# A change to a kernel

A Trainium2 kernel in raw Bass. Each change is traced through the code before it is run; then its result is given, and at the end why.

## The inputs

From the reference program:

~~~python
D_MODEL = 1024
BATCH = 1
SEQ = 512
DEPTH = 2
CTX_LEN = 256
GRID_W = 64
BLOCK = 128
WINDOW = 128
ROPE_BASE = 10000.0
EPS = 1e-6
N_MOD = 6
D_FF = 4 * D_MODEL
A_HEADS = 4
A_HEAD_DIM = D_MODEL // 8
A_WIDTH = A_HEADS * A_HEAD_DIM
A_GATES = 4 * A_HEADS
B_HEADS = 8
B_KV_HEADS = 2
B_HEAD_DIM = D_MODEL // 16
B_WIDTH = B_HEADS * B_HEAD_DIM
B_KV_WIDTH = B_KV_HEADS * B_HEAD_DIM
AB_IN = 4 * A_WIDTH + A_GATES + B_WIDTH + 2 * B_KV_WIDTH
AB_OUT = A_WIDTH + B_WIDTH
C_HEADS = 8
C_KV_HEADS = 2
C_HEAD_DIM = D_MODEL // 8
C_WIDTH = C_HEADS * C_HEAD_DIM
C_KV_WIDTH = C_KV_HEADS * C_HEAD_DIM
C_IN = C_WIDTH + 2 * C_KV_WIDTH
D_MIX = D_MODEL
HEAD_DIM = 64
A_WIDTH_2 = A_HEADS * HEAD_DIM
A_CHUNK = 128
B_DK = 64
B_DV = 64
B_WIDTH_2 = B_HEADS * B_DV
B_CONV = 4
B_CHUNK = 64
C_HEADS_2 = 4
C_DK = 32
C_DV = 64
C_KEY = C_HEADS_2 * C_DK
C_WIDTH_2 = C_HEADS_2 * C_DV
C_RANK = 16
C_TAU = 16.0
C_CHUNK = 64
D_FF_2 = 2816
ALPHA = (2.0 * DEPTH) ** 0.25
EPS_2 = 1e-5
def setup_inputs(seed=0):
    out = dict(first_inputs(seed))
    for name, value in second_inputs(seed + 1).items():
        if name != "x":
            out[name + "_2"] = value
    return out
def setup_inputs(seed=0):
    import zlib
    import numpy as np
    out = dict(_drawn_inputs(seed))
    spreads = {}
    factors = {'norm1_g': 3.129,
     'mlstm_norm_g': 8.0,
     'swa_q_norm_g': 8.0,
     'swa_k_norm_g': 8.0,
     'swa_sink': 8.0,
     'c_q_norm_g': 8.0,
     'c_k_norm_g': 8.0,
     'sgu_ln_g_2': 8.0,
     'sgu_ln_b_2': 57.543,
     'sgu_b_2': 3.502,
     'gdn_norm_g_2': 2.838,
     'gla_gate_b_2': 8.0,
     'gla_norm_g_2': 5.131}
    for name, (base, spread) in spreads.items():
        noise = np.random.default_rng([zlib.crc32(name.encode()), seed]).standard_normal(out[name].shape)
        drawn = base * np.exp(spread * noise) if base else spread * noise
        out[name] = __import__('jax').numpy.asarray(drawn.astype(out[name].dtype))
    for name, factor in factors.items():
        out[name] = (out[name] * factor).astype(out[name].dtype)
    return out
~~~

## The kernel

This version passes the check below. Parts that the changes do not touch are left out, as marked.

~~~python
from contextlib import ExitStack
import numpy as np
import concourse.bass as bass
from concourse import mybir
F32 = mybir.dt.float32
F32R = mybir.dt.float32r
ALU = mybir.AluOpType
ACT = mybir.ActivationFunctionType
AX = mybir.AxisListType.X
P = 128
D = 1024
KD = D // P
CTX = 256
SEQ = 512
TOK = CTX + SEQ
# ... lines 16 to 23 left out
ALL = [(0, 384), (384, 768)]
LAT = [(256, 768)]
# ... lines 26 to 28 left out
VECS = [("c", 8), ("c_ctx", 8), ("ada_b", 96), ("norm1_g", 16), ("norm2_g", 16), ("mlstm_g", 4),
# ... lines 30 to 32 left out
        ("gla_gb", 2), ("gla_g", 2), ("eps1", 1), ("eps2", 1), ("epsl", 1), ("one", 1)]
VOFF = {}
_o = 0
for _n, _w in VECS:
    VOFF[_n] = (_o, _w)
# ... lines 38 to 44 stand in the diff
def offsets(names):
    at, out = 0, {}
    for name, cols in names:
        out[name] = at
        at += cols
    return out, at
SHARED_AT, N_SHARED = offsets(SHARED)
FIRST_AT, N_FIRST = offsets(FIRST)
SECOND_AT, N_SECOND = offsets(SECOND)
def consts():
    r, c = np.arange(P)[:, None], np.arange(P)[None, :]
    a = {}
    a["ident"] = (r == c)
    a["ones"] = np.ones((P, P))
    a["blk64"] = (r // 64 == c // 64)
# ... lines 60 to 66 stand in the diff
    a["m_ge"] = (c >= r)
    for name, base, heads in (("self", 0, 4), ("selb", 32, 4), ("sel", 0, 8)):
        a[name] = np.concatenate([np.broadcast_to(r == base + h, (P, P)) for h in range(heads)], 1)
    a["selp"] = np.concatenate([(r == 2 * p + c // 64) for p in range(4)], 1)
    a["m_gla"] = (c >= r) & (c // 64 == r // 64)
    a["bd_gla"] = (r // 32 == np.arange(256)[None, :] // 64)
    t = np.arange(512)[None, :]
    a["rs128"] = np.broadcast_to(t % 128 != 0, (P, 512))
# ... lines 75 to 80 stand in the diff
    row, col = (t // 64).astype(np.float32), (t % 64).astype(np.float32)
    pairs = head_dim // 4
    inv = (np.float32(10000.0) ** (-np.arange(pairs, dtype=np.float32) / np.float32(pairs))).astype(np.float32)
    ang = np.concatenate([inv[:, None] * row[None], inv[:, None] * col[None]], 0)
    reps = P // ang.shape[0]
    return np.tile(np.cos(ang), (reps, 1)).astype(np.float32), np.tile(np.sin(ang), (reps, 1)).astype(np.float32)
def ftiles(w, cols, kt=KD):
    return [(w, k, c, P) for c in range(cols[0], cols[1], P) for k in range(kt)]
def down_tiles(w, rows):
    return [(w, k, c, P) for c in range(0, D, P) for k in range(rows[0], rows[1])]
def lead(w, cols, tiles):
    return ttiles(w, (cols[0], cols[0] + tiles * P)) + ftiles(w, (cols[0] + tiles * P, cols[1]))
# ... lines 93 to 102 left out
def ttiles(w, cols, kt=KD):
    return [(w, k, c, P) for k in range(kt) for c in range(cols[0], cols[1], P)]
# ... lines 105 to 107 left out
def stream():
    s = []
    for c in range(0, ADA_FIRST * P, 512):
        s += ttiles("ada0", (c, c + 512))
    s += lead("ab", (0, 1024), 3) + ftiles("ab", (1536, 2048)) + ftiles("ab", (2064, 2576)) + ftiles("ab", (2576, 2704))
# ... lines 113 to 119 stand in the diff
            if f is None:
                w = f"in{l}"
                s += lead(w, (0, 512), 4) + ftiles(w, (512, 2048)) + ftiles(w, (2048, 2560))
                s += ftiles(f"gates{l}", (0, P)) + ftiles(w, (2576, 2832)) + ftiles(w, (3088, 3344))
                s += ttiles(w, (2832, 3088)) + lead(f"out{l}", (0, D), 4)
# ... lines 125 to 130 left out
class Signal:
    def __init__(self, sem):
        self.sem = sem
        self.seen = {}
    def at(self, who, k):
        return self.seen.get(who, 0) + k + 1
    def advance(self, who, n):
        self.seen[who] = self.seen.get(who, 0) + n
    def next(self, who, step=1):
        self.seen[who] = self.seen.get(who, 0) + step
        return self.seen[who]
class Out:
    def __init__(self, bank, ready, who, freed, reuse):
        self.bank, self.ready, self.who, self.freed, self.reuse = bank, ready, who, freed, reuse
# ... lines 145 to 147 left out
        self.first = 0
# ... lines 149 to 155 left out
def program(nc, xT_d, vec_d, shared_d, first_d, second_d, gup_d, sguw_d, sgub_d, crow_d, ada_d, w_d, out_d):
    with ExitStack() as ctx:
        def sb(name, cols):
            return ctx.enter_context(nc.sbuf_tensor(name, [P, cols], F32))
        def signal(name):
            return Signal(ctx.enter_context(nc.semaphore(name)))
# ... lines 162 to 166 left out
        X, H = XH[:, 0:KD, :], XH[:, KD:2 * KD, :]
        H_r = nc.alloc_sbuf_tensor_at("H_r", [P, KD, TOK], F32R, offset=nc.sbuf_base - KD * TOK * 4)
        ring, ring_lo = with_rounded("ring", [P, RING, SLAB, P])
        ring_hi = ctx.enter_context(nc.sbuf_tensor("ring_hi", [P, RING, SLAB, P], F32R))
        ARENA = 24608
# ... lines 172 to 178 stand in the diff
        small = sb("small", 160)
        PS = ctx.enter_context(nc.psum_tensor("PS", [P, 8, 512], F32))
        def V(name, i=0, n=1):
            return vec[:, VOFF[name][0] + i:VOFF[name][0] + i + n]
        def C(name, i=0, n=P):
            if name in SHARED_AT:
                return con[:, SHARED_AT[name] + i:SHARED_AT[name] + i + n]
            at = FIRST_AT[name] if name in FIRST_AT else SECOND_AT[name]
            return con2[:, at + i:at + i + n]
        def area(at, *dims, of=arena):
            n = int(np.prod(dims))
            assert at + n <= ARENA, (at, n)
            a = of[:, at:at + n]
            if len(dims) == 2:
                return a.rearrange("p (a b) -> p a b", a=dims[0])
            if len(dims) == 3:
                return a.rearrange("p (a b c) -> p a b c", a=dims[0], b=dims[1])
            return a
        vec_loaded = signal("vectors_loaded")
        loaded = signal("inputs_loaded")
        rope_loaded = signal("rope_loaded")
# ... lines 200 to 207 left out
        evac = {"act": signal("evacuated_by_act"), "dve": signal("evacuated_by_dve")}
# ... lines 209 to 211 left out
        dve_step = signal("dve_step")
# ... lines 213 to 226 left out
        def a_link(act, ins):
            ins.then_inc(act_step.sem, 1)
            act.wait_ge(act_step.sem, act_step.next("act"))
        def v_link(dve, ins):
            ins.then_inc(dve_step.sem, 1)
            dve.wait_ge(dve_step.sem, dve_step.next("dve"))
        def end_stage(eng, who):
            eng.drain().then_inc(stage.sem, 1)
            eng.wait_ge(stage.sem, stage.next(who, 3))
# ... lines 236 to 259 left out
        def high_up_to(act, slab):
            while Splits.high < min(slab, N_SLABS):
                n = Splits.high
                act.wait_ge(slab_loaded[n % RING].sem, 16 * (n // RING + 1))
                nc.scalar.activation(ring_hi[:, n % RING, :, :], ring[:, n % RING, :, :], ACT.Copy).then_inc(hi_ready.sem, 1)
# ... lines 265 to 277 left out
        def first_mean_pe(pe):
            pe.wait_ge(part_sum.sem, part_sum.next("pe"))
            pe.matmul(PS[:, 1, :], C("ones"), scratch[:], start=True, stop=True).then_inc(first_mean.sem, 1)
        def row_sums_pe(pe, t):
            if t["sums"] == "mean":
# ... lines 283 to 288 left out
                pe.wait_ge(evac["dve"].sem, o.freed)
                pe.matmul(PS[:, 1, :], C("ones"), X[:, t["m"], lo:hi], start=False, stop=True).then_inc(sum_ready.sem, 1)
                pe.wait_ge(tile_sq.sem, tile_sq.next("pe", KD))
                pe.matmul(PS[:, 0, :], C("ones"), sq_buf(t, t["m"], lo, hi), start=False, stop=True).then_inc(sum_ready.sem, 1)
# ... lines 293 to 297 left out
            for i, (lo, hi) in enumerate(t["segs"]):
                pe.wait_ge(tile_sq.sem, tile_sq.at("pe", (KD - 1) * n + i))
                pe.matmul(PS[:, i, 0:hi - lo], C("ones"), sq_buf(t, t["m"], lo, hi), start=False, stop=True).then_inc(sum_ready.sem, 1)
            tile_acc.advance("pe", (KD - 2) * n)
            tile_sq.advance("pe", KD * n)
        def squares_act(act, t):
# ... lines 304 to 306 left out
            if t["sums"] == "mean":
                for k in range(KD - 2) if m == KD - 3 else range(m, m + 1) if m >= KD - 2 else ():
                    act.wait_ge(mean_used.sem, mean_used.next("act"))
                    buf = sq_buf(t, k, *t["segs"][0])
                    nc.scalar.activation(buf, buf, ACT.Square).then_inc(tile_sq.sem, 1)
                return
            for o, (lo, hi) in zip(t["outs"], t["segs"]):
                act.wait_ge(evac["dve"].sem, o.freed)
                nc.scalar.activation(sq_buf(t, m, lo, hi), X[:, m, lo:hi], ACT.Square).then_inc(tile_sq.sem, 1)
# ... lines 316 to 327 left out
        def sums_ahead_dve(dve, t):
# ... lines 329 to 333 left out
            if m == KD - 3:
# ... lines 335 to 337 left out
                nc.vector.tensor_scalar(mean[:], PS[:, 1, :], 2.0 / D, None, ALU.mult).then_inc(first_used.sem, 1)
# ... lines 339 to 343 left out
        def sums_dve(dve, t):
# ... lines 345 to 348 left out
            dve.wait_ge(evac["dve"].sem, o.freed)
# ... lines 350 to 364 left out
        def gemm_pe(pe, tiles):
            at = 0
            while at < len(tiles):
                unit = tiles[at:at + tiles[at].get("together", 1)]
                at += len(unit)
                for o in [o for t in unit for o in t["outs"]]:
                    if o.reuse:
# ... lines 372 to 377 stand in the diff
                        pe.wait_ge(unit[0]["input_ready"][0].sem, unit[0]["input_ready"][1][k])
                    for t in unit:
                        w_hi, w_lo, last_of_slab = split_tiles(pe, t["n"])
                        for o, (lo, hi) in zip(t["outs"], t["segs"]):
                            x_hi, x_lo = t["rhs"](k, lo, hi)
# ... lines 383 to 387 left out
                                    ins = pe.matmul(PS[:, o.bank, 0:t["n"] * P], x, w.rearrange("p a b -> p (a b)"), **flags)
                            if k == kt - 1:
                                ins.then_inc(mm_done.sem, 1)
                        if last_of_slab:
                            if k == kt - 1:
# ... lines 393 to 398 stand in the diff
            tiles[0]["together"] = n
            for t in tiles[:n]:
                t["last_slab"] = tiles[n - 1]["last_slab"]
            return tiles
        ada_loaded = [signal(f"ada_half_loaded{i}") for i in range(ADA_SLOTS)]
# ... lines 404 to 439 left out
        def gain(l, s, n):
# ... lines 441 to 448 left out
        def gemm_evac(eng, who, tiles):
            for i, t in enumerate(tiles + [dict(late=None), dict(late=None)]):
                if who == "act" and i >= 2 and tiles[i - 2]["late"]:
                    tiles[i - 2]["late"](eng)
                if i >= len(tiles):
                    continue
                if who == "act":
# ... lines 456 to 461 stand in the diff
                    split_up_to(eng, t["last_slab"] + 3)
                    for n in t.get("ada_sum", []):
# ... lines 464 to 469 stand in the diff
                    if o.who == who:
                        eng.wait_ge(mm_done.sem, o.ready)
                        width = hi - lo if t["mode"] == "F" else t["n"] * P
                        t["ev"](eng, PS[:, o.bank, 0:width], lo, hi).then_inc(evac[who].sem, 1)
# ... lines 474 to 477 left out
        banks = Banks()
# ... lines 479 to 483 left out
        def ftile(rhs, segs, who, ev, kt=KD, post=None, late=None):
            return dict(mode="F", n=1, kt=kt, segs=segs, rhs=rhs, ev=ev, post=post, late=late, outs=[banks.take(who) for _ in segs],
                        last_slab=planned(kt))
        def ttile(rhs, toks, n, who, ev):
            return dict(mode="T", n=n, kt=KD, segs=[(P * t, P * t + P) for t in toks], rhs=rhs, ev=ev, post=None, late=None,
                        outs=[banks.take(who) for _ in toks], last_slab=planned(KD * n))
        XHI = area(18464, KD, TOK, of=arena_r)
        XHI2 = area(20480, KD, SEQ, of=arena_r)
        def x_h(k, lo, hi):
# ... lines 493 to 512 left out
        def split_dve(src, second, segs):
            def fn(dve):
                for k in range(KD):
                    for lo, hi in segs:
                        split_input(dve, src, second, k, lo, hi)
                    split_ahead(dve, k, 3)
            return fn
        def copy_act(dst, scale=1.0):
# ... lines 521 to 526 stand in the diff
            return ev
        def copy_dve(dst):
            def ev(eng, ps, lo, hi):
                return nc.vector.tensor_copy(dst(lo, hi), ps)
            return ev
        def rows_dve_to(pieces, first):
            def ev(eng, ps, lo, hi):
                for dst, at, n in pieces:
                    ins = nc.vector.tensor_copy(dst[0:n, lo - first:hi - first], ps[at:at + n])
                return ins
# ... lines 537 to 558 left out
        def inverse_roots(act, segs, eps, centred):
# ... lines 560 to 564 left out
            def power(i):
                r = root(i)[:, 0:segs[i][1] - segs[i][0]]
                nc.scalar.activation(r, r, ACT.Exp, scale=-0.5).then_inc(std_ready.sem, 1)
# ... lines 568 to 581 left out
        def first_squares_act(act, segs):
            for k in range(KD):
                if k % 3 == 0:
                    fetch_slab(act, ACT_SLABS[k // 3])
                for lo, hi in segs:
                    nc.scalar.activation(tmp_sq[:, k, lo:hi], X[:, k, lo:hi], ACT.Square).then_inc(sq_ready.sem, 1)
            nc.scalar.activation(small[:, 159:160], V("one"), ACT.Ln)
        def first_sums_pe(pe, segs):
            for i, (lo, hi) in enumerate(segs):
                pe.wait_ge(first_acc.sem, first_acc.at("pe", (KD - 2) * len(segs) + i))
                pe.matmul(PS[:, i, 0:hi - lo], C("ones"), tmp_sq[:, 0, lo:hi], start=True, stop=True).then_inc(sum_ready.sem, 1)
# ... lines 593 to 647 left out
        def modulate(l, n):
            def affine(act, k, lo, hi):
                for s, a, b in streams(lo, hi):
                    ins = nc.scalar.activation(H[:, k, a:b], H[:, k, a:b], ACT.Identity,
                                               bias=mods[:, l, s, 24 * n + k:24 * n + k + 1], scale=amul[:, l, s, n, k:k + 1])
                return ins
            return affine
        def layer_norm_affine(name, l):
            def affine(act, k, lo, hi):
                return nc.scalar.activation(X[:, k, lo:hi], H[:, k, lo:hi], ACT.Identity, bias=V(name + "_b", 8 * l + k),
                                            scale=V(name + "_g", 8 * l + k))
# ... lines 659 to 662 left out
        def ada_act(act):
# ... lines 664 to 667 left out
            nc.scalar.activation(cs[:, :, 1], V("c_ctx", 0, 8), ACT.Silu).then_inc(silu_c.sem, 1)
# ... lines 669 to 672 left out
            for i in range(N_ADA):
                act.wait_ge(ada_out.sem, i + 1)
                nc.scalar.activation(ada_rows[0:2, 512 * i:512 * i + 512], PS[0:2, 2 + i, :], ACT.Copy).then_inc(ada_row.sem, 1)
        def later_loads(act):
# ... lines 677 to 679 left out
            act.dma_start(con2[:, 0:FIRST_AT["cos128"]], first_d[:, 0:FIRST_AT["cos128"]]).then_inc(first_loaded.sem, 16)
# ... lines 681 to 704 left out
        def ada_dve(dve):
# ... lines 706 to 709 left out
            dve.wait_ge(std_ready.sem, std_ready.next("dve", len(ALL)))
# ... lines 711 to 721 left out
        HSQ, HRS = 4, 8
        def head_norm(items, at):
            sq = [area(at + 512 * i, 512) for i in range(HSQ)]
# ... lines 725 to 728 left out
            def act_fn(act):
                for g in range(0, len(items), per):
                    group = range(g, min(g + per, len(items)))
                    for i in group:
                        if i >= HSQ:
                            act.wait_ge(hn_sum.sem, hn_sum.at("act", i - HSQ))
                        nc.scalar.activation(sq[i % HSQ][:, 0:width(items[i])], items[i][0], ACT.Square).then_inc(hn_sq.sem, 1)
                    for i in group:
                        act.wait_ge(hn_sum.sem, hn_sum.at("act", i))
                        if i >= HRS:
                            act.wait_ge(hn_done.sem, hn_done.at("act", i - HRS))
                        it = items[i]
                        ins = nc.scalar.activation(rs[i % HRS][:, 0:width(it)], PS[:, i % 8, 0:width(it)], ACT.Ln, bias=V(it[4]), scale=it[3])
                    a_link(act, ins)
                    for i in group:
                        r = rs[i % HRS][:, 0:width(items[i])]
                        nc.scalar.activation(r, r, ACT.Exp, scale=-0.5).then_inc(hn_std.sem, 1)
                hn_sum.advance("act", len(items))
                hn_done.advance("act", len(items))
            def pe_fn(pe):
                for i, it in enumerate(items):
                    pe.wait_ge(hn_sq.sem, hn_sq.at("pe", i))
                    if i >= 8:
                        pe.wait_ge(hn_std.sem, hn_std.at("pe", i - 8))
                    pe.matmul(PS[:, i % 8, 0:width(it)], C(it[2]), sq[i % HSQ][:, 0:width(it)], start=True, stop=True).then_inc(hn_sum.sem, 1)
                hn_sq.advance("pe", len(items))
                hn_std.advance("pe", len(items))
            def dve_fn(dve):
                for i, (src, dst, _, _, _, gain, extra) in enumerate(items):
                    r = rs[i % HRS][:, 0:src.shape[-1]]
                    dve.wait_ge(hn_std.sem, hn_std.at("dve", i))
                    ins = nc.vector.scalar_tensor_tensor(out=dst, in0=src, scalar=gain, in1=r, op0=ALU.mult, op1=ALU.mult)
                    if extra is not None:
                        v_link(dve, ins)
                        ins = nc.vector.tensor_tensor(dst, dst, extra, ALU.mult)
                    ins.then_inc(hn_done.sem, 1)
                hn_std.advance("dve", len(items))
            return pe_fn, act_fn, dve_fn
        rope_rot, rope_used = signal("rotated_ready"), signal("rotated_used")
        def rope(tiles, d, at):
            def pe_fn(pe):
                for i, t in enumerate(tiles):
                    if i >= 4:
                        pe.wait_ge(rope_used.sem, rope_used.at("pe", i - 4))
# ... lines 773 to 780 stand in the diff
                    nc.vector.tensor_tensor(tmp, PS[:, i % 4, :], C(f"sin{d}", 0, 512), ALU.mult)
                    v_link(dve, nc.vector.tensor_tensor(t, t, C(f"cos{d}", 0, 512), ALU.mult))
                    nc.vector.tensor_tensor(t, t, tmp, ALU.add).then_inc(rope_used.sem, 1)
                rope_rot.advance("dve", len(tiles))
            return pe_fn, dve_fn
        at_s, at_nb, at_p = signal("scores_ready"), signal("minus_max_ready"), signal("exp_ready")
        at_n, at_t, at_tc = signal("probs_normed"), signal("probs_turned"), signal("turned_probs_copied")
        at_o, at_oc = signal("head_outputs_ready"), signal("head_outputs_copied")
        def attention(groups, scale, p_at, pt_at, by_diagonal):
            units = [(g, j) for g in groups for j in range(4)]
            probs = [area(p_at + 768 * i, 768) for i in range(3)]
            turned = [area(pt_at + 3072 * i, 6, 512) for i in range(2)]
# ... lines 793 to 803 left out
            def pe_fn(pe):
                for i in range(n + 3):
                    if i < n:
                        g, j = units[i]
                        if i >= 2:
                            pe.wait_ge(at_p.sem, at_p.at("pe", i - 2))
                        ins = pe.matmul(PS[:, 2 * (i % 2), 256:512], g["q"][j], g["k"][j][:, 0:CTX], start=True, stop=True)
                        if g["lat"]:
# ... lines 812 to 827 stand in the diff
                        kts = key_tiles(g)
                        pe.wait_ge(at_n.sem, at_n.at("pe", u))
                        if u >= 1:
                            pe.wait_ge(at_tc.sem, at_tc.at("pe", u - 1))
                        for t in range(len(kts)):
# ... lines 833 to 840 left out
            def dve_fn(dve):
                for i in range(n + 1):
                    if i < n:
                        g, j = units[i]
                        dve.wait_ge(at_s.sem, at_s.at("dve", i))
                        for c_, mask in g["masks"]:
                            s_c = s_all(i, g)[:, c_:c_ + P]
                            ins = nc.vector.tensor_tensor(s_c, s_c, C(mask), ALU.add)
                        if g["masks"]:
                            v_link(dve, ins)
                        v_link(dve, nc.vector.tensor_reduce(col(i, 0), s_all(i, g), AX, ALU.max))
                        if g["sinks"]:
                            v_link(dve, nc.vector.tensor_scalar(col(i, 1), col(i, 0), scale, g["sinks"][j], ALU.mult, ALU.max))
                            ins = nc.vector.tensor_scalar(col(i, 2), col(i, 1), -1.0, None, ALU.mult)
                        else:
                            ins = nc.vector.tensor_scalar(col(i, 2), col(i, 0), -scale, None, ALU.mult)
                        ins.then_inc(at_nb.sem, 1)
                    if i >= 1:
                        u = i - 1
                        g, j = units[u]
                        dve.wait_ge(at_p.sem, at_p.at("dve", u))
                        if g["sinks"]:
                            v_link(dve, nc.vector.tensor_tensor(col(u, 3), col(u, 3), col(u, 4), ALU.add))
                        v_link(dve, nc.vector.reciprocal(col(u, 5), col(u, 3)))
                        if by_diagonal:
                            if u >= 3:
                                dve.wait_ge(at_t.sem, at_t.at("dve", u - 3))
                            nc.vector.tensor_scalar(diag(u), C("ident"), col(u, 5), None, ALU.mult).then_inc(at_n.sem, 1)
                        else:
                            nc.vector.tensor_scalar(probs[u % 3][:, 0:nk(g)], probs[u % 3][:, 0:nk(g)], col(u, 5), None,
                                                    ALU.mult).then_inc(at_n.sem, 1)
                at_s.advance("dve", n)
                at_p.advance("dve", n)
                at_t.advance("dve", n)
            def act_fn(act):
                for i in range(n + 4):
                    if i < n:
                        g, j = units[i]
                        act.wait_ge(at_nb.sem, at_nb.at("act", i))
                        if i >= 3:
                            act.wait_ge(at_t.sem, at_t.at("act", i - 3))
                        if g["sinks"]:
                            nc.scalar.activation(col(i, 4), g["sinks"][j], ACT.Exp, bias=col(i, 2))
                        nc.scalar.activation(probs[i % 3][:, 0:nk(g)], s_all(i, g), ACT.Exp, bias=col(i, 2), scale=scale,
                                             accum_out=col(i, 3)).then_inc(at_p.sem, 1)
                    if 2 <= i < n + 2:
                        u = i - 2
                        g, j = units[u]
                        gi = u // 4
                        act.wait_ge(at_t.sem, at_t.at("act", u))
                        if j == 0 and gi >= 2:
                            act.wait_ge(at_o.sem, at_o.at("act", gi - 2))
# ... lines 893 to 900 stand in the diff
                at_t.advance("act", n)
                at_o.advance("act", len(groups))
            return pe_fn, act_fn, dve_fn
        qa, ka, oa, qb = (area(3072 * i, 4, TOK) for i in range(4))
        kb, gi, gf = area(12288, TOK), area(13056, TOK), area(13824, TOK)
        va = area(14592, 6, 4 * 129).rearrange("p t (h c) -> p t h c", h=4)
        vb = area(17688, 6, P)
        def to(dst):
            return lambda lo, hi: dst[:, lo:hi]
# ... lines 910 to 922 left out
        def residual(l, gate, m):
            def ev(eng, ps, lo, hi):
                for s, a, b in streams(lo, hi):
                    ins = nc.vector.scalar_tensor_tensor(out=X[:, m, a:b], in0=ps[:, a - lo:b - lo],
                                                         scalar=mods[:, l, s, gate + m:gate + m + 1],
                                                         in1=X[:, m, a:b], op0=ALU.mult, op1=ALU.add)
                return ins
# ... lines 930 to 935 left out
        def split_hidden(h_hi, h, h_lo):
            def post(dve, o, lo, hi):
                dve.wait_ge(evac[o.who].sem, o.freed)
# ... lines 939 to 951 left out
        def mlp_plans(l, segs):
# ... lines 953 to 956 left out
            def relu_sq(m):
                def ev(eng, ps, lo, hi):
                    d = h[:, m, lo - off:hi - off]
                    a_link(eng, nc.scalar.activation(d, ps, ACT.Relu))
                    return nc.scalar.activation(d, d, ACT.Square)
# ... lines 962 to 986 left out
        def gates_act(act):
# ... lines 988 to 991 left out
            nc.scalar.activation(T1, T1, ACT.Ln, bias=V("one")[0:64]).then_inc(gate_act.sem, 1)
# ... lines 993 to 1040 left out
        def mlstm_pe(pe):
# ... lines 1042 to 1058 left out
            for n, (i, s) in enumerate(STEPS):
# ... lines 1060 to 1067 left out
                for d in range(2):
                    a, b, _ = reach(d, s, lo, hi)
                    for u in range(a // P, b // P):
                        first = 0 if d == 0 or lo else u
                        last = lo // P + u if d == 0 else hi // P - 1
# ... lines 1073 to 1075 left out
        def mlstm_act(act):
# ... lines 1077 to 1081 left out
            for n, (i, s) in enumerate(STEPS):
# ... lines 1083 to 1087 left out
                for d in range(2):
                    a, b, q = reach(d, s, lo, hi)
                    bias = gt[:, s, d, h:h + 1]
# ... lines 1091 to 1142 left out
        def mlstm_out_act(act):
            rs = small[:, 136:160]
            a_link(act, nc.scalar.activation(rs, rs, ACT.Ln, bias=V("eps1"), scale=1.0 / P))
            nc.scalar.activation(rs, rs, ACT.Exp, scale=-0.5).then_inc(mo_std.sem, 1)
# ... lines 1147 to 1181 left out
        def b_groups():
            out = []
            for blk in range(NT):
                if blk < NCT:
                    lat, masks = None, []
                else:
                    a, b = max(blk - 1, NCT), min(blk + 2, NT)
                    lat = (a * P, b * P)
                    masks = [(CTX + (t - a) * P, m) for t, m in ((blk - 1, "neg_ge"), (blk + 1, "neg_le")) if a <= t < b]
                for kv in range(2):
                    heads = [4 * kv + j for j in range(4)]
                    half = [64 * (h % 2) for h in heads]
                    def put(ps, kv=kv, blk=blk):
                        for par in range(2):
                            ins = nc.scalar.activation(H[64 * par:64 * par + 64, 4 + 2 * kv:6 + 2 * kv, blk * P:blk * P + P],
                                                       ps[:, par::2, :], ACT.Copy)
                        return ins
                    out.append(dict(q=[qb[o:o + 64, h // 2, blk * P:blk * P + P] for h, o in zip(heads, half)],
# ... lines 1200 to 1219 stand in the diff
                for kv in range(2):
                    def put(ps, kv=kv, blk=blk):
                        return nc.scalar.activation(H[:, 4 * kv:4 * kv + 4, CTX + blk * P:CTX + blk * P + P], ps, ACT.Copy)
                    out.append(dict(q=[qc[:, 4 * kv + j, blk * P:blk * P + P] for j in range(4)], k=[kc[:, kv, :]] * 4,
                                    v=lambda kt, kv=kv: vc[:, kt, P * kv:P * kv + P], lat=(CTX, TOK), masks=[], sinks=None, put=put, m=P))
# ... lines 1225 to 1238 left out
        def ffn_plans(l):
# ... lines 1240 to 1243 left out
            for q in range(PARTS[2]):
                up = []
                for m in range(n):
                    a = ftile(x_x, LAT, "act", lambda eng, ps, lo, hi, m=m: nc.scalar.activation(h[:, m, :], ps, ACT.Silu))
                    def times(eng, ps, lo, hi, m=m, gate_out=a["outs"][0]):
                        eng.wait_ge(evac["act"].sem, gate_out.freed)
# ... lines 1250 to 1252 left out
                def add_to(m, first):
                    def ev(eng, ps, lo, hi):
                        return nc.vector.scalar_tensor_tensor(out=X[:, m, lo:hi], in0=X[:, m, lo:hi], scalar=ALPHA if first else 1.0, in1=ps,
                                                              op0=ALU.mult, op1=ALU.add)
# ... lines 1257 to 1263 left out
        def conv_dve(l, t):
            y, x = area(SC + 2048 + 512 * (t % 4), 512), qkv[:, t, :]
            tap = [V("conv", 48 * l + 12 * i + t) for i in range(4)]
            def post(dve, o, lo, hi):
                dve.wait_ge(evac[o.who].sem, o.freed)
# ... lines 1269 to 1300 left out
        def mix_plan():
            def ev_for(m):
                def ev(eng, ps, lo, hi):
                    return nc.vector.scalar_tensor_tensor(out=X[:, m, lo:hi], in0=X[:, m, lo:hi], scalar=ALPHA, in1=ps,
                                                          op0=ALU.mult, op1=ALU.add)
# ... lines 1306 to 1330 left out
        def units_pe(pe, l):
# ... lines 1332 to 1357 left out
            for h in range(4):
                o = 64 * (h % 2)
                for n in range(NLT):
                    dst = PS[o:o + 64, h // 2, P * n:P * n + P]
# ... lines 1362 to 1382 left out
        def units_act(act, l):
# ... lines 1384 to 1387 left out
            nc.scalar.activation(e1, e1, ACT.Ln, bias=V("one")).then_inc(ga_log.sem, 1)
# ... lines 1389 to 1394 left out
            nc.scalar.activation(rstd[:], rstd[:], ACT.Exp, scale=-0.5).then_inc(sg_std.sem, 1)
# ... lines 1396 to 1399 left out
            nc.scalar.activation(kdec, kdec, ACT.Exp).then_inc(ga_exp.sem, 1)
            act.wait_ge(sg_t.sem, sg_t.next("act"))
            nc.scalar.activation(Y[:, 6, :], PS[:, 2, :], ACT.Copy)
            nc.scalar.activation(Y[:, 7, :], PS[:, 3, :], ACT.Copy).then_inc(sg_tc.sem, 1)
            act.wait_ge(ga_kt.sem, ga_kt.next("act"))
            nc.scalar.activation(kdt, PS[:, 5, :].rearrange("p (a b) -> p a b", a=4), ACT.Copy).then_inc(ga_ktc.sem, 1)
# ... lines 1406 to 1468 left out
        def rows_act(act, l):
# ... lines 1470 to 1475 left out
            nc.scalar.activation(small[0:8, 56:57], V("a_log", l)[0:8], ACT.Exp).then_inc(gr_exp.sem, 1)
# ... lines 1477 to 1479 left out
            nc.scalar.activation(R4[64:72, :], s1, ACT.Exp).then_inc(gr_r4.sem, 1)
            act.wait_ge(gr_t.sem, gr_t.next("act"))
            nc.scalar.activation(R4T, PS[:, 0, :].rearrange("p (a b) -> p a b", a=4), ACT.Copy).then_inc(gr_tc.sem, 1)
        def rows_dve(dve, l):
# ... lines 1484 to 1495 left out
            for i in range(8):
# ... lines 1497 to 1502 left out
                src = heads(PS[:, (i + 1) % 8, :])
# ... lines 1504 to 1507 left out
        def rows_pe(pe, l):
            def turn(i):
# ... lines 1510 to 1607 left out
        def form_act(act):
            for h in range(8):
                act.wait_ge(so_arg.sem, so_arg.next("act"))
                nc.scalar.activation(pt_of(h).all, pt_of(h).all, ACT.Exp).then_inc(so_exp.sem, 1)
        def solve_act(act):
            for g in range(2):
                act.wait_ge(so_y.sem, so_y.next("act"))
                for q in (1, 3):
                    nc.scalar.activation(Y32[quad(q), 16 * g:16 * g + 16, :], PS[quad(q), q - 1 + g, :].rearrange("p (m c) -> p m c", m=16),
                                         ACT.Copy).then_inc(so_yc.sem, 1)
            for g in range(2):
                act.wait_ge(so_off.sem, so_off.next("act"))
                nc.scalar.activation(X64[quad(1), 16 * g:16 * g + 16, 0:32], PS[quad(1), 4 + g, :].rearrange("p (m c) -> p m c", m=16),
                                     ACT.Copy, scale=-1.0).then_inc(so_offa.sem, 1)
            for r in range(4):
# ... lines 1623 to 1625 left out
                nc.scalar.activation(Y64[TOP, 8 * (r % 2):8 * (r % 2) + 8, :], PS[TOP, r, :].rearrange("p (m c) -> p m c", m=8),
                                     ACT.Copy).then_inc(so_zc.sem, 1)
# ... lines 1628 to 1691 left out
        S = area(11264, 4, P)
# ... lines 1693 to 1738 left out
        def rec_act(act):
            nc.scalar.activation(egx[0:8, :], de[0:8, :], ACT.Exp).then_inc(re_eg0.sem, 1)
            act.wait_ge(re_gt.sem, re_gt.next("act"))
            nc.scalar.activation(gtot, PS[:, 0, 0:16].rearrange("p (q n) -> p q n", q=4), ACT.Exp).then_inc(re_gtx.sem, 1)
            for n in range(4):
# ... lines 1744 to 1746 left out
                nc.scalar.activation(uu, PS[:, 3 if n == 0 else 2, :], ACT.Copy).then_inc(re_u.sem, 1)
# ... lines 1748 to 1774 left out
        def rope_act(act):
            act.dma_start(con2[:, FIRST_AT["cos128"]:N_FIRST], first_d[:, FIRST_AT["cos128"]:N_FIRST]).then_inc(rope_loaded.sem, 16)
        def second_loads(l):
            def fn(act):
                if l == 0:
                    act.dma_start(con2[:, 0:N_SECOND], second_d).then_inc(small_loaded.sem, 16)
# ... lines 1781 to 1788 left out
        def add(pe=None, act=None, dve=None, barrier=True):
            stages.append((pe, act, dve, barrier))
        def add_gemm(tiles, before=None):
            tiles[0]["input_ready"] = (xlo_ready, Fresh.need)
            def act_fn(e):
                if before:
                    before(e)
                gemm_evac(e, "act", tiles)
            add(lambda e: gemm_pe(e, tiles), act_fn, lambda e: gemm_evac(e, "dve", tiles), barrier="sums" not in tiles[-1])
        class Norms:
            affine = 0
        def add_norm(segs, eps, centred, affine, last=False):
            Norms.affine += KD * len(segs)
            def dve_fn(e):
                norm_dve(e, segs, centred, last)
            add(None, lambda e: norm_act(e, segs, eps, centred, affine), dve_fn, barrier=last)
            split_tiles_of(segs)
        def add_split(src, second, segs):
            add(None, lambda e: (high_up_to(e, Splits.high + 1), high_up_to(e, Splits.high + 1)), split_dve(src, second, segs), barrier=False)
            split_tiles_of(segs)
        add(ada_pe, lambda e: (ada_act(e), later_loads(e)), ada_dve)
        add(None, lambda e: scaled_act(e, ALL, modulate(0, 0)), lambda e: first_norm_dve(e, ALL), barrier=False)
        split_tiles_of(ALL)
        Norms.affine += KD * len(ALL)
        add_gemm(ab_plan(), before=silu_rows_act)
# ... lines 1814 to 1818 left out
        add(dup_pe, dup_act, None)
        add(*attn_b)
        add_split(H, False, ALL)
        add_gemm(out_plan(0, ALL))
        add_norm(ALL, "eps1", False, modulate(0, 1))
# ... lines 1824 to 1831 stand in the diff
        add_norm(LAT, "eps1", False, modulate(1, 1))
        add_gemm(mlp_plans(1, LAT))
        add_split(X, True, LAT)
        for l in range(2):
# ... lines 1836 to 1872 left out
        def _(sp):
# ... lines 1874 to 1881 left out
            for k in range(KD):
                sp.wait_ge(affine_done.sem, Norms.affine - KD + k + 1)
                sp.dma_start(out_d[P * k:P * k + P, :], X[:, k, CTX:TOK]).then_inc(stored.sem, 16)
            sp.wait_ge(stage.sem, 3 * sum(barrier for _, _, _, barrier in stages))
            sp.wait_ge(stored.sem, 16 * KD)
def kernel(**inputs):
# ... lines 1888 to 1898 left out
    packed = dict(
# ... lines 1900 to 1908 left out
        eps1=np.full((P, 1), EPS1), eps2=np.full((P, 1), EPS2), epsl=np.full((P, 1), EPSL), one=np.ones((P, 1)))
# ... lines 1910 to 1913 left out
        for c, n, at in pieces:
# ... lines 1915 to 1928 left out
    shared, first, second = consts()
# ... lines 1930 to 1934 left out
    ins, args = {}, []
# ... lines 1936 to 1943 left out
~~~

## The check

Each version is built for the chip and then run in the instruction-level simulator with its race detector on. The run must end, and the outputs must be finite and agree with the reference within bounds. A version can fail by a data race, a semaphore race, a deadlock, NaN or inf, wrong values, a read of memory that it has not written, or a refusal by the build. The simulator fills memory that was never written with NaN and refuses most reads of bytes that still belong to an earlier tile.

## Change 1, to the kernel above

~~~diff
--- before.py
+++ after.py
@@ -38,7 +38,7 @@
     _o += _w
 NVEC = _o
 SHARED = [("ident", 128), ("ones", 128), ("blk64", 128), ("neg_ge", 128), ("neg_le", 128)]
-FIRST = [("rot64", 128), ("rot128", 128), ("dup0", 128), ("dup1", 128), ("self", 512), ("selb", 512),
+FIRST = [("rot64", 128), ("dup0", 128), ("dup1", 128), ("self", 512), ("selb", 512),
          ("cos64", 512), ("sin64", 512), ("cos128", 512), ("sin128", 512)]
 SECOND = [("m_ge", 128), ("sel", 1024), ("selp", 512), ("m_gla", 128), ("bd_gla", 256),
           ("rs128", 512), ("rs64", 512)]
@@ -60,7 +60,7 @@
     def rot(n):
         h = n // 2
         return np.where((c % n < h) & (r == c + h), -1.0, 0.0) + np.where((c % n >= h) & (r == c - h), 1.0, 0.0)
-    a["rot64"], a["rot128"] = rot(64), rot(128)
+    a["rot64"] = rot(64)
     a["dup0"], a["dup1"] = (r == c % 64), (r == 64 + c % 64)
     a["neg_ge"] = np.where(c >= r, 0.0, NEG)
     a["neg_le"] = np.where(c <= r, 0.0, NEG)
@@ -75,6 +75,7 @@
     a["rs64"] = np.broadcast_to(t % 64 != 0, (P, 512))
     a["cos64"], a["sin64"] = rope_tables(64)
     a["cos128"], a["sin128"] = rope_tables(128)
+    a["sin128"] = np.where(r < 64, a["sin128"], -a["sin128"])
     return [np.concatenate([np.asarray(a[n], np.float32) for n, _ in group], 1) for group in (SHARED, FIRST, SECOND)]
 def rope_tables(head_dim):
     t = np.arange(SEQ)
@@ -113,7 +114,8 @@
     s += ftiles("gates", (0, P))
     s += ttiles("ab", (1024, 1536)) + ttiles("ab", (2704, 2832))
     s += lead("abo", (0, D), 3) + mlp_stream(["m1_0"], "m2_0", FF1, PARTS[0], 3)
-    s += lead("cw", (0, 1280), 4) + ttiles("cw", (1280, 1536)) + lead("co", (0, D), 4)
+    s += [("cw", k, c, P) for k in range(KD) for c in (1024, 1152, 0, 128)] + ftiles("cw", (256, 1024))
+    s += ttiles("cw", (1280, 1536)) + lead("co", (0, D), 4)
     s += mlp_stream(["m1_1"], "m2_1", FF1, PARTS[1], 4)
     for l in range(2):
         for f in ("f", None, "g"):
@@ -172,7 +174,7 @@
         arena, arena_r = with_rounded("arena", [P, ARENA])
         vec = sb("vec", NVEC)
         con = sb("con", N_SHARED)
-        con2 = sb("con2", max(N_FIRST, N_SECOND))
+        con2 = sb("con2", max(N_FIRST, N_SECOND + 4 * P))
         mods = ctx.enter_context(nc.sbuf_tensor("mods", [P, 2, 2, 48], F32))
         amul = ctx.enter_context(nc.sbuf_tensor("amul", [P, 2, 2, 2, 8], F32))
         cs = ctx.enter_context(nc.sbuf_tensor("cs", [P, 8, 2], F32))
@@ -372,6 +374,8 @@
                         pe.wait_ge(evac[o.reuse[0]].sem, o.reuse[1])
                 kt = unit[0]["kt"]
                 for k in range(kt):
+                    if k in unit[0].get("beside_pe_at", {}):
+                        unit[0]["beside_pe_at"][k](pe)
                     if k == 0 and unit[0].get("sums") == "mean" and unit[0]["m"] == KD - 3:
                         first_mean_pe(pe)
                     if "input_ready" in unit[0]:
@@ -393,6 +397,8 @@
                                 Weights.used.append((mm_done, t["outs"][-1].ready))
                             else:
                                 used_up(ins)
+                if "beside_pe" in unit[-1]:
+                    unit[-1]["beside_pe"](pe)
             if "sums" in tiles[-1]:
                 row_sums_pe(pe, tiles[-1])
         def together(tiles, n):
@@ -456,6 +462,8 @@
                     high_up_to(eng, t["last_slab"] + 3)
                     for n in t.get("ada_load", []):
                         ada_fetch(eng, n)
+                    if "beside_act" in t:
+                        t["beside_act"](eng)
                 if who == "act" and "sums" in t:
                     squares_act(eng, t)
                 if who == "dve":
@@ -464,6 +472,8 @@
                         ada_half(eng, n)
                     if "ada_close" in t:
                         ada_close(eng, *t["ada_close"])
+                    if "beside_dve" in t:
+                        t["beside_dve"](eng)
                     if "sums" in t:
                         sums_ahead_dve(eng, t)
                 for o, (lo, hi) in zip(t["outs"], t["segs"]):
@@ -521,6 +531,35 @@
             def ev(eng, ps, lo, hi):
                 return nc.scalar.activation(dst(lo, hi), ps, ACT.Copy, scale=scale)
             return ev
+        def copy_square(dst, sq):
+            def ev(eng, ps, lo, hi):
+                nc.scalar.activation(dst(lo, hi), ps, ACT.Copy)
+                return nc.scalar.activation(sq(lo, hi), ps, ACT.Square)
+            return ev
+        bn_sum, bn_std = signal("head_sums_beside_ready"), signal("head_std_beside_ready")
+        def norm_beside(group, mat, scale, gain, rotate, turn):
+            def pe_fn(pe):
+                for j, (src, sq, o) in enumerate(group):
+                    pe.wait_ge(evac["act"].sem, o.freed)
+                    if bn_sum.seen.get("pe", 0) >= 2:
+                        pe.wait_ge(bn_std.sem, bn_sum.seen["pe"] - 1)
+                    pe.matmul(PS[:, j, 0:src.shape[-1]], C(mat), sq, start=True, stop=True).then_inc(bn_sum.sem, 1)
+                    bn_sum.advance("pe", 1)
+            def act_fn(act):
+                for j, (src, sq, o) in enumerate(group):
+                    act.wait_ge(bn_sum.sem, bn_sum.next("act"))
+                    ins = nc.scalar.activation(sq, PS[:, j, 0:src.shape[-1]], ACT.Ln, bias=V("eps1"), scale=scale)
+                a_link(act, ins)
+                for src, sq, o in group:
+                    nc.scalar.activation(sq, sq, ACT.Exp, scale=-0.5).then_inc(bn_std.sem, 1)
+            def dve_fn(dve):
+                for src, sq, o in group:
+                    dve.wait_ge(bn_std.sem, bn_std.next("dve"))
+                    ins = nc.vector.scalar_tensor_tensor(out=src, in0=src, scalar=gain, in1=sq, op0=ALU.mult, op1=ALU.mult)
+                v_link(dve, ins)
+                for t, tmp in turn:
+                    rotate(dve, t, tmp)
+            return pe_fn, act_fn, dve_fn
         def func_act(dst, func):
             def ev(eng, ps, lo, hi):
                 return nc.scalar.activation(dst(lo, hi), ps, func)
@@ -773,8 +812,6 @@
                     pe.matmul(PS[:, i % 4, :], C(f"rot{d}"), t, start=True, stop=True).then_inc(rope_rot.sem, 1)
                 rope_used.advance("pe", len(tiles))
             def dve_fn(dve):
-                if d == 128:
-                    dve.wait_ge(rope_loaded.sem, 16)
                 for i, t in enumerate(tiles):
                     tmp = area(at + 512 * (i % 2), 512)
                     dve.wait_ge(rope_rot.sem, rope_rot.at("dve", i))
@@ -812,16 +849,20 @@
                             lo, hi = g["lat"]
                             ins = pe.matmul(PS[:, 2 * (i % 2) + 1, 0:hi - lo], g["q"][j], g["k"][j][:, lo:hi], start=True, stop=True)
                         ins.then_inc(at_s.sem, 1)
-                    if i >= 3 and (i - 3) % 4 == 3:
-                        gi, g = (i - 3) // 4, units[i - 3][0]
+                    if i >= 6:
+                        gi, quarter = (i - 6) // 4, (i - 6) % 4
+                        g = groups[gi]
                         kts = key_tiles(g)
-                        pe.wait_ge(at_tc.sem, at_tc.at("pe", i - 3))
-                        if gi >= 2:
-                            pe.wait_ge(at_oc.sem, at_oc.at("pe", gi - 2))
-                        for t, kt in enumerate(kts):
-                            ins = pe.matmul(PS[0:g["m"], 6 + gi % 2, :], g["v"](kt), turned[gi % 2][:, t, :],
+                        if quarter == 0:
+                            pe.wait_ge(at_tc.sem, at_tc.at("pe", 4 * gi + 3))
+                            if gi >= 2:
+                                pe.wait_ge(at_oc.sem, at_oc.at("pe", gi - 2))
+                        last = gi == len(groups) - 1
+                        for t in range(0 if last else len(kts) * quarter // 4, len(kts) if last else len(kts) * (quarter + 1) // 4):
+                            ins = pe.matmul(PS[0:g["m"], 6 + gi % 2, :], g["v"](kts[t]), turned[gi % 2][:, t, :],
                                             start=(t == 0), stop=(t == len(kts) - 1))
-                        ins.then_inc(at_o.sem, 1)
+                        if last or quarter == 3:
+                            ins.then_inc(at_o.sem, 1)
                     if 2 <= i < n + 2:
                         u = i - 2
                         g, j = units[u]
@@ -893,8 +934,9 @@
                         kt = len(key_tiles(g))
                         src = PS[:, 4:6, :].rearrange("p a b -> p (a b)")[:, 0:kt * P].rearrange("p (a b) -> p a b", a=kt)
                         nc.scalar.activation(turned[gi % 2][:, 0:kt, j * P:j * P + P], src, ACT.Copy).then_inc(at_tc.sem, 1)
-                    if i >= 4 and (i - 4) % 4 == 3:
-                        gi, g = (i - 4) // 4, units[i - 4][0]
+                    if i == n + 3 or (i >= 10 and (i - 10) % 4 == 0):
+                        gi = len(groups) - 1 if i == n + 3 else (i - 10) // 4
+                        g = groups[gi]
                         act.wait_ge(at_o.sem, at_o.at("act", gi))
                         g["put"](PS[0:g["m"], 6 + gi % 2, :].rearrange("p (h q) -> p h q", h=4)).then_inc(at_oc.sem, 1)
                 at_nb.advance("act", n)
@@ -1200,20 +1242,42 @@
                                     k=[kd[o:o + 64, kv, :] for o in half], v=lambda kt, kv=kv: vb[:, kt, 64 * kv:64 * kv + 64],
                                     lat=lat, masks=masks, sinks=[V("sink", h) for h in heads], put=put, m=64))
             return out
-        attn_b = attention(b_groups(), 64 ** -0.5, 3072, 18464, True)
+        attn_b = attention(b_groups(), 64 ** -0.5, 3072, 18464, False)
         qc = area(0, 8, 512)
         kc = area(4096, 2, TOK)
         vc = area(5632, 6, 256)
+        sqk, sqq = area(7168, 2, TOK), area(8704, 8, 512)
+        turn_c = [area(12800 + 512 * i, 512) for i in range(2)]
+        def rotate_c(dve, t, tmp):
+            sin = C("sin128", 0, 512)
+            nc.vector.tensor_tensor(tmp[0:64], t[64:128], sin[64:128], ALU.mult)
+            v_link(dve, nc.vector.tensor_tensor(tmp[64:128], t[0:64], sin[0:64], ALU.mult))
+            v_link(dve, nc.vector.tensor_tensor(t, t, C("cos128", 0, 512), ALU.mult))
+            nc.vector.tensor_tensor(t, t, tmp, ALU.add)
         def c_plan():
-            t = [ftile(x_h, LAT, "act", copy_act(to_lat(qc[:, m, :]))) for m in range(8)]
-            t += [ftile(x_h, ALL, "dve", copy_dve(to(kc[:, m, :]))) for m in range(2)]
+            banks.first = 2
+            t = [ftile(x_h, ALL, "act", copy_square(to(kc[:, m, :]), to(sqk[:, m, :]))) for m in range(2)]
+            t += [ftile(x_h, LAT, "act", copy_square(to_lat(qc[:, m, :]), to_lat(sqq[:, m, :]))) for m in range(8)]
             t.append(ttile(x_h, range(NT), 2, "act", copy_act(lambda lo, hi: vc[:, lo // P, :])))
+            banks.first = 0
+            def k_group(m):
+                return norm_beside([(kc[:, m, a:b], sqk[:, m, a:b], o) for (a, b), o in zip(ALL, t[m]["outs"])], "ones", 1.0 / P, V("c_k"),
+                                   rotate_c, [(kc[:, m, CTX:TOK], turn_c[0])])
+            def q_group(m):
+                return norm_beside([(qc[:, i, :], sqq[:, i, :], t[2 + i]["outs"][0]) for i in (m, m + 1)], "ones", 1.0 / P, V("c_q"),
+                                   rotate_c, [(qc[:, m + i, :], turn_c[i]) for i in range(2)])
+            for at, g in ((4, k_group(0)), (5, k_group(1)), (6, q_group(0)), (7, q_group(2)), (8, q_group(4))):
+                t[at]["beside_pe"], t[at + 1]["beside_act"], t[at + 1]["beside_dve"] = g
+            last_pe, t[10]["beside_act"], t[10]["beside_dve"] = q_group(6)
+            t[10]["beside_pe_at"] = {3: last_pe}
+            first_turn = t[5]["beside_dve"]
+            def first_dve(dve):
+                dve.wait_ge(rope_loaded.sem, 16)
+                first_turn(dve)
+            t[5]["beside_dve"] = first_dve
             return together(t, 4)
         def to_lat(dst):
             return lambda lo, hi: dst[:, lo - CTX:hi - CTX]
-        qk_norm_c = head_norm([(qc[:, m, :], qc[:, m, :], "ones", 1.0 / P, "eps1", V("c_q"), None) for m in range(8)]
-                              + [(kc[:, m, a:b], kc[:, m, a:b], "ones", 1.0 / P, "eps1", V("c_k"), None) for m in range(2) for a, b in ALL], 18432)
-        rope_c = rope([qc[:, m, :] for m in range(8)] + [kc[:, m, CTX:TOK] for m in range(2)], 128, 18432)
         def c_groups():
             out = []
             for blk in range(NLT):
@@ -1824,8 +1888,6 @@
         add_gemm(mlp_plans(0, ALL))
         add_norm(ALL, "eps1", False, modulate(1, 0))
         add_gemm(c_plan(), before=rope_act)
-        add(*qk_norm_c)
-        add(rope_c[0], None, rope_c[1])
         add(*attn_c)
         add_split(H, False, LAT)
         add_gemm(out_plan(1, LAT))
~~~

### Trace

1. Hunks in order.
- FIRST loses rot128; `con2` becomes `max(N_FIRST, N_SECOND + 4 * P)`; sin128 is negated for rows 64 to 127.
- `stream()` puts cw columns 1024, 1152, 0, 128 first, k outermost.
- `gemm_pe` and `gemm_evac` gain the hooks `beside_pe_at`, `beside_pe`, `beside_act`, `beside_dve`.
- New `copy_square` and `norm_beside`: PSUM banks 0 and 1, semaphores bn_sum and bn_std.
- `rope` drops its rope_loaded wait.
- `attention`: output matmuls in quarters, puts moved; attn_b takes by_diagonal False.
- `c_plan`: k first on act, squares into sqk and sqq, norms and rotation inside the GEMM; two stages removed.

2. Constants. FIRST is 128+256+1024+2048 = 3456 columns, formerly 3584. SECOND is 128+1024+512+128+256+1024 = 3072, plus 512 gives 3584. So con2 keeps its old size, and any user of the 512 columns past N_SECOND still fits. cos128 now starts at 2432, directly after sin64 (1920 to 2432). The DMA in `rope_act` covers 2432 to 3456. Both ends take their offsets from FIRST_AT.

3. Is the rotation sign right? rot128 gave out[c] = -t[c+64] for c < 64 and +t[c-64] otherwise, times sin[c]. The table tiles 64 rows twice, so sin[c+64] = sin[c]. The new `tmp[0:64] = t[64:128] * sin[64:128]` carries the negated half, and `tmp[64:128] = t[0:64] * sin[0:64]` the positive one. They agree. Each instruction's two SBUF inputs start in the same quadrant (2 and 2, then 0 and 0), as the Trainium skill's VectorE page asks; only the output differs.

4. Read-after-write in `rotate_c`. The first product has no link of its own, but the second is linked, and the Trainium skill calls the VectorE queue strict FIFO, so waiting for the second covers the first. The multiply by cos is linked before the add. The last add leaves t and tmp unlinked. turn_c[0] is rewritten by the next group only after that group's `v_link(dve, ins)` on its norm. The two q tiles of a group use turn_c[0] and turn_c[1]. At the end of the GEMM, `barrier="sums" not in tiles[-1]` is True, so the stage barrier stands before attn_c.

5. Weight order. Tiles are k0, k1, q0 to q7, v. `together(t, 4)` takes k0, k1, q0, q1, with k outermost, and the stream issues (1024, 1152, 0, 128) per k. Next `ftiles("cw", (256, 1024))` is q2 to q7, column by column, then the v columns. The count is 32+48+16 = 96, formerly 32+48+16. It matches.

6. PSUM in the first unit: k0 and k1 have two segments each, q0 and q1 one, so 6 outs. With `banks.first = 2` that is exactly banks 2 to 7, if `Banks` cycles from first to 7; its body is left out. The v tile has 6 outs, reusing the banks of t4 to t9, all evacuated by act before i = 10. Banks 0 and 1 held the preceding row sums; the first unit waits `input_ready` for every k, which lies behind that norm's reads.

7. norm_beside counts. Matmul number n uses bank n%2, since each group has two items. For n = 2 PE waits bn_std >= 1, so the Exp of item 0 has finished, and its Ln, the reader of bank 0, came earlier on act. For n = 11 it waits >= 10, so item 9, the last reader of bank 1, is done. sq is written by Square, whose completion raises evac act; PE waits `o.freed`; act overwrites sq with Ln only after bn_sum. `a_link` on the second Ln covers both before Exp. DVE reads src and sq after bn_std, which also follows the Copy into src in act order.

8. Can the hooks deadlock? k_group(0): PE after t4 waits evac of t0; act reaches it at i = 0. Act at i = 5 waits bn_sum 1 and 2, whose matmuls stand after t4, already issued. After t5 PE waits bn_std 1 and 2, produced at act i = 5. q_group(0) after t6 needs t2, t3; act i = 7. q_group(4) after t8 needs t6, t7; act i = 9. The last: in t10 at k = 3 PE waits for evac of t8, t9 and bn_std 9 and 10, all from act i <= 9. Act at i = 10 first runs `high_up_to(last_slab + 3)`, which may need PE to progress through t10; PE is not blocked on act i = 10, so it progresses. DVE at i = 10 also splits ahead before its hook. For t5, act looks two slabs ahead while PE may stall after t5; the ring must hold a few slabs, and RING is in left-out lines. PE has consumed up to about the last slab of t5 there, so a ring of four would do.

9. Arena: qc 0 to 4096, kc to 5632, vc to 7168, sqk 7168 to 8704, sqq to 12800, turn_c to 13824; XHI starts at 18464. No overlap. The earlier stage has no barrier: could its hidden buffers still be read? The first write of sqk follows mm_done of c tiles, after every k's input_ready, hence after all earlier PE matmuls and the DVE norm. That orders the reads the printed lines show; ada slot placement is left out.

10. Rope load. `first_dve` waits rope_loaded 16 at t5's DVE hook, before the first reader of cos128 or sin128, and later readers follow on DVE. The removed wait is replaced.

11. Attention, n = 4G. PE at i = 6 is group 0, quarter 0, waiting at_tc for unit 3. Transposes of unit 3 were issued at i = 5 and act copies them at i = 5. For two key tiles the quarters cover nothing, tile 0, nothing, tile 1; quarter 3 always has a matmul, so `ins` is its own. For 5 tiles: 0, 1, 2, then 3 and 4. At i = n+2, gi = G-1, quarter 0, and `last` does all. Nothing else writes banks 6 and 7 between quarters, so accumulation groups survive interleaving.

12. Act puts: i = 10 is gi 0, i = n+2 is gi G-2, i = n+3 is G-1; all G are covered. at_o of gi rises at PE i = 4gi+9, for the last group at i = n+2. The copy into turned[gi%2] for group gi+2 comes at act i = 4gi+10 and waits at_o(gi); PE reaches 4gi+9 needing act only to 4gi+8. PE's at_oc wait at 4gi+6 needs the put at act 4gi+2. No cycle.

13. attn_b with by_diagonal False: DVE scales probs[u%3] in place after at_p, raising at_n; PE waits at_n; act rewrites the slot after at_t(i-3). Ordered. The choice of the transpose operand is in left-out lines, though the branch existed before.

14. Weighing. No printed line shows a fault. The riskiest new access is the norm matmul into banks 0 and 1 while Ln reads; `pe.wait_ge(bn_std.sem, bn_sum.seen["pe"] - 1)` closes it. Remaining doubt lies in `Banks`, RING and arena users that are left out. The forecast is that the version passes.

Verdict before the run: it passes the check (chance of passing: 84 in 100).

### Result

The version passed the check. It also gave the right result on a Trainium2 chip.

## Why change 1 passed

A near version failed with a data race:

~~~text
RaceCondition: Single-core race (core 0)
WRITE(arena) without proper synchronization with prior op READ(arena) which is DVE instruction #1411, but this WRITE is only synchronized with DVE instructions through #1410.
Prior Instruction I-25539 : DVE TensorTensor wait:S[dve_step]>=438 out=[dt.float32@arena_set+12800:[[24608, 64], [1, 512]]] in=[dt.float32@arena_set+1579264:[[24608, 64], [1, 512]], dt.float32@con2_set+232320:[[3584, 64], [1, 512]]] op=AluOpType.mult 
[cut]
~~~

From that version to this one:

~~~diff
--- before.py
+++ after.py
@@ -1252,5 +1252,5 @@
             sin = C("sin128", 0, 512)
             nc.vector.tensor_tensor(tmp[0:64], t[64:128], sin[64:128], ALU.mult)
-            nc.vector.tensor_tensor(tmp[64:128], t[0:64], sin[0:64], ALU.mult)
+            v_link(dve, nc.vector.tensor_tensor(tmp[64:128], t[0:64], sin[0:64], ALU.mult))
             v_link(dve, nc.vector.tensor_tensor(t, t, C("cos128", 0, 512), ALU.mult))
             nc.vector.tensor_tensor(t, t, tmp, ALU.add)
~~~

The place where the near version broke is `rotate_c`. Its two half products read `t` and write `tmp`, and the next instruction overwrites all of `t` with `t * cos`. In this version the second product stands inside `v_link(dve, ...)`, which raises `dve_step` and makes DVE wait before the in-place multiply.

The near version lacks that link. Its message blames a WRITE of the arena against the READ by DVE #1411, a TensorTensor multiply with output at `arena_set+12800` over 64 partitions and a `con2` operand. The write is synchronized only through #1410. 12800 is `turn_c[0]`; the input address 1579264 equals 64 × 24608 + 4352, so the input is partitions 64 to 127 at column 4352, which is `kc` (4096) plus `CTX` (256). That is the first product, `tmp[0:64]`. The cut message does not print the writer; likely it is the cos multiply, the next write of `t`.

The rule comes from the message: for these two VectorE instructions, a wait or an explicit drain must cover the earlier access even on one engine. One link after the second product covers the first as well, which this version's pass shows for the checker. The Trainium skill's VectorE page measures stale same-engine read-after-write without a semaphore; whether the near version goes wrong on a chip is not run.

The trace in hindsight. Step 4 decided it: it named the linked second product and why one link covers both. Step 11 recounts correctly: with n = 4G, i = n+2 gives (4G-4)//4 = G-1 and quarter 0, and its "For 5 tiles: 0, 1, 2, then 3 and 4" holds, as 5·q//4 gives 0, 1, 2, 3, 5 for q from 0 to 4. Steps 6, 8, 9 and 13 leaned on left-out lines (`Banks`, `RING`, the arena's other users, the transpose operand); the pass settles those doubts for this build.

To carry over. When a change adds a VectorE sequence that reads parts of a tile and then overwrites all of it in place, check that a wait or an explicit drain after the last of those reads stands before the overwrite; one link on the later of two such reads was enough here.
